# A change to a kernel

A Trainium2 kernel in raw Bass for eight cores. Each change is traced through the code before it is run; then its result is given, and at the end why.

## The inputs

From the reference program:

~~~python
D_MODEL = 1024
BATCH = 1
SEQ = 2048
DEPTH = 1
N_MIXERS = 3
D_FF = 4 * D_MODEL
RMS_EPS = 1e-6
NEG_INF = -1e30
NUM_BUCKETS = 32
REL_MAX_DISTANCE = 2048
DA_HEAD_DIM = 64
DA_HEADS = D_MODEL // (2 * DA_HEAD_DIM)
DA_Q_BLOCK = 128
LRU_WIDTH = D_MODEL
LRU_BLOCK_WIDTH = 256
LRU_BLOCKS = LRU_WIDTH // LRU_BLOCK_WIDTH
CONV_WIDTH = 4
LRU_C = 8.0
DIL_HEAD_DIM = 64
DIL_HEADS = D_MODEL // DIL_HEAD_DIM
DIL_PATTERNS = ((128, 1), (512, 4), (2048, 16))
DIL_GROUPS = len(DIL_PATTERNS)
BAND_BLOCK = 128
N_BIAS_COLS = 2 * DA_HEADS
kernel_name = 'hybrid_diffattn_rglru_dilated_adaln'
_drawn_inputs = setup_inputs
def setup_inputs(seed: int = 0) -> dict:
    key = jax.random.key(seed)
    ks = iter(jax.random.split(key, 40))
    n_a = len(range(0, DEPTH, N_MIXERS))
    n_b = len(range(1, DEPTH, N_MIXERS))
    n_c = len(range(2, DEPTH, N_MIXERS))
    D, W = D_MODEL, LRU_WIDTH
    def nrm(shape, scale):
        return jax.random.normal(next(ks), shape, jnp.float32) * scale
    def gain(shape):
        return 1.0 + nrm(shape, 0.05)
    inp = {}
    inp['x'] = nrm((BATCH, SEQ, D), 1.0)
    inp['c'] = nrm((BATCH, D), 1.0)
    inp['rel_bias'] = nrm((NUM_BUCKETS, N_BIAS_COLS), 0.5)
    inp['w_ada'] = nrm((DEPTH, D, 6 * D), 0.5 * D ** -0.5)
    inp['b_ada'] = nrm((DEPTH, 6 * D), 0.02)
    inp['norm_mix'] = gain((DEPTH, D))
    inp['norm_mlp'] = gain((DEPTH, D))
    inp['mlp_w1'] = nrm((DEPTH, D, D_FF), D ** -0.5)
    inp['mlp_w2'] = nrm((DEPTH, D_FF, D), D_FF ** -0.5)
    inp['da_w_qkv'] = nrm((n_a, D, 3 * D), D ** -0.5)
    inp['da_w_o'] = nrm((n_a, D, D), D ** -0.5)
    inp['da_q_gain'] = gain((n_a, DA_HEAD_DIM))
    inp['da_k_gain'] = gain((n_a, DA_HEAD_DIM))
    inp['da_lam_q1'] = nrm((n_a, DA_HEAD_DIM), 0.1)
    inp['da_lam_k1'] = nrm((n_a, DA_HEAD_DIM), 0.1)
    inp['da_lam_q2'] = nrm((n_a, DA_HEAD_DIM), 0.1)
    inp['da_lam_k2'] = nrm((n_a, DA_HEAD_DIM), 0.1)
    inp['da_sub_gain'] = gain((n_a, 2 * DA_HEAD_DIM))
    inp['lru_w_in'] = nrm((n_b, D, 2 * W), D ** -0.5)
    inp['lru_conv_w'] = nrm((n_b, CONV_WIDTH, W), CONV_WIDTH ** -0.5)
    inp['lru_conv_b'] = nrm((n_b, W), 0.02)
    inp['lru_w_x'] = nrm((n_b, LRU_BLOCKS, LRU_BLOCK_WIDTH, LRU_BLOCK_WIDTH), LRU_BLOCK_WIDTH ** -0.5)
    inp['lru_b_x'] = nrm((n_b, W), 0.02)
    inp['lru_w_a'] = nrm((n_b, LRU_BLOCKS, LRU_BLOCK_WIDTH, LRU_BLOCK_WIDTH), LRU_BLOCK_WIDTH ** -0.5)
    inp['lru_b_a'] = nrm((n_b, W), 0.02)
    a_c = jax.random.uniform(next(ks), (n_b, W), jnp.float32, minval=0.9, maxval=0.999)
    a0 = a_c ** (1.0 / LRU_C)
    inp['lru_a_param'] = jnp.log(a0) - jnp.log1p(-a0)
    inp['lru_w_out'] = nrm((n_b, W, D), W ** -0.5)
    inp['dil_w_qkv'] = nrm((n_c, D, DIL_GROUPS * 3 * D), D ** -0.5)
    inp['dil_w_o'] = nrm((n_c, D, D), D ** -0.5)
    inp['dil_q_gain'] = gain((n_c, DIL_HEAD_DIM))
    inp['dil_k_gain'] = gain((n_c, DIL_HEAD_DIM))
    return inp
def setup_inputs(seed=0):
    import zlib
    import numpy as np
    out = dict(_drawn_inputs(seed))
    spreads = {}
    factors = {'norm_mix': 8.0,
     'da_q_gain': 8.0,
     'da_k_gain': 8.0,
     'da_lam_q1': 8.0,
     'da_lam_k1': 28.46,
     'da_lam_q2': 8.0,
     'da_lam_k2': 8.0,
     'da_sub_gain': 4.732,
     'norm_mlp': 3.26}
    for name, (base, spread) in spreads.items():
        noise = np.random.default_rng([zlib.crc32(name.encode()), seed]).standard_normal(out[name].shape)
        drawn = base * np.exp(spread * noise) if base else spread * noise
        out[name] = __import__('jax').numpy.asarray(drawn.astype(out[name].dtype))
    for name, factor in factors.items():
        out[name] = (out[name] * factor).astype(out[name].dtype)
    return out
~~~

## The kernel

This version passes the check below. Parts that the changes do not touch are left out, as marked.

~~~python
import itertools
import math
from contextlib import ExitStack
import concourse.bass as bass
import numpy as np
from concourse import mybir
F32 = mybir.dt.float32
F32R = mybir.dt.float32r
ALU = mybir.AluOpType
ACT = mybir.ActivationFunctionType
CORES = 8
P = 128
# ... lines 13 to 18 left out
BANK = 512
# ... lines 20 to 156 left out
def keep_busy(nc, keep, ps, n):
    for _ in range(n):
        nc.tensor.matmul(ps, keep.ones[:], keep.ident[:], start=True, stop=True)
def project(nc, ins, keep, scr, shared):
# ... lines 161 to 206 left out
    with ExitStack() as ctx:
# ... lines 208 to 245 left out
        ps_t = [pb(f"ps_q{i}", [P, BANK]) for i in range(2)]
# ... lines 247 to 343 left out
        with nc.Block() as block:
# ... lines 345 to 450 left out
            def _(act):
# ... lines 452 to 467 left out
                def bias_row(n):
                    w = min(BANK, DIAG - n * BANK)
                    act.wait_ge(row_mm, n + 1)
                    nc.scalar.copy(row[:, n * BANK:n * BANK + w], ps_t[n % 2][0:2 * HEADS, 0:w]).then_inc(row_ok, 1)
# ... lines 472 to 493 left out
                def x_deviations(n):
                    act.wait_ge(root_mm, n + 1)
                    at = slice(n * GN, n * GN + GN) if n < GROUPS else slice(TOKENS, TOKENS + TILES)
                    nc.scalar.activation(root[:, at], ps_t[0][:, at], ACT.Sqrt, bias=keep.eps[:], scale=1.0 / D
# ... lines 498 to 511 left out
                def gained(u):
# ... lines 513 to 515 left out
                    nc.scalar.activation(done[:, u.n % 2], ps_t[u.of_kind % 2][:], ACT.Copy, scale=gain[:]
# ... lines 517 to 569 left out
                for u in units[TOKENS - 1:]:
# ... lines 571 to 592 left out
                    if u.n == LAST_V + 5:
                        act.wait_ge(lam_mm, 1)
                        nc.scalar.activation(lam[:, 2:4], ps_b[:, 0:2], ACT.Exp).then_inc(exp_a, 1)
                        nc.scalar.copy(kn[0:6 * DB, 0:P], ps_t[0][0:6 * DB, 0:P]).then_inc(exp_a, 1)
# ... lines 597 to 829 left out
            def _(pe):
                def bias_row(n):
# ... lines 832 to 835 left out
                    for part, r in enumerate((rel_hi, rel_lo)):
                        mm = nc.tensor.matmul(ps_t[n % 2][0:2 * HEADS, 0:w], r[:], hot_r[:, n % 2, 0:w],
# ... lines 838 to 862 left out
                def square_sums(g):
# ... lines 864 to 866 left out
                    for k in range(GN):
                        at = g * GN + k
                        mm = nc.tensor.matmul(ps_t[0][:, at:at + 1], summed(g)[:, k * P:(k + 1) * P], keep.one[:],
                                              start=True, stop=True)
                    mm.then_inc(root_mm, 1)
                def own_square_sums():
                    pe.wait_ge(own_ok, GROUPS)
                    pe.wait_ge(xsd_ok, GROUPS)
                    for t in range(TILES):
                        at = TOKENS + t
                        mm = nc.tensor.matmul(ps_t[0][:, at:at + 1], own_sum[:, t], keep.one[:], start=True, stop=True)
                    mm.then_inc(root_mm, 1)
                def gates_and_lambda():
                    pe.wait_ge(mod_d, 6)
                    pe.wait_ge(qk_ok, units[LAST_V - 1].of_kind + 1)
                    nc.tensor.transpose(ps_t[0][0:6 * DB, 0:P], keep.mod[:], keep.ident[:])
# ... lines 883 to 930 left out
                def transposes(u):
# ... lines 932 to 937 left out
                    for k in range(BANK // P):
                        at = slice(k * P, (k + 1) * P)
                        mm = nc.tensor.transpose(ps_t[u.of_kind % 2][:, at], kn[:, at], square)
# ... lines 941 to 951 left out
                keep_busy(nc, keep, ps_t[0][:, 0:P], 8)
# ... lines 953 to 989 left out
def attend(nc, ins, keep, scr, shared, ahead, o_all, dens):
    KB = S // P
    KC = S // BANK
    QB = BANK // P
    CH = [(1, c) for c in range(KC)] + [(0, c) for c in range(HALF // BANK)]
    WEIGHTS = [(t, c) for c in range(HALF // BANK) for t in (1, 0)] + [(1, c) for c in range(HALF // BANK, KC)]
    LAST = {c: n for n, (t, c) in enumerate(WEIGHTS)}
    N = len(CH)
    T1 = KC
    STEPS = HEADS * N
    AHEAD = 2
    BEHIND = N + 1
# ... lines 1002 to 1008 left out
    assert SUMS_AT > BEHIND + ROOT_HEADS * N - 1 + VAR_AT
    WO_HI_AT = [STEPS - 5, STEPS - 4]
    WO_LO_AT = [STEPS - 4, STEPS - 3]
    def stored_values(eng):
        for i in range(2):
            eng.wait_ge(shared.done_out[i], 16 * (len(projection_units()) // 2))
    def head_at(n, after):
        h = (n - after) // N - 1
        return [h] if (n - after) % N == 0 and 0 <= h < HEADS else []
# ... lines 1018 to 1023 left out
    with ExitStack() as ctx:
# ... lines 1025 to 1032 left out
        low = sb("low", [P, 2, 2, N])
# ... lines 1034 to 1037 left out
        ps_t = [pb(f"ps_t{i}", [P, BANK]) for i in range(2)]
# ... lines 1039 to 1065 left out
        with nc.Block() as block:
            @block.sync
            def _(sp):
                def load_qk(h):
                    if h >= 2:
                        sp.wait_ge(s_mm, N * (h - 1))
                    shared.load_q(sp, scr, h)
                    shared.load_k(sp, scr, h)
                def load_bias(h):
                    if h >= 2:
                        sp.wait_ge(add_ok, 2 * N * (h - 1))
                    shared.load_bias(sp, scr, h)
                def load_wo(half):
                    sp.wait_ge(add_ok, 2 * N * (HEADS - 1 + half))
                    for h in range(HALF_HEADS):
                        sp.dma_start(shared.wo_raw[half][:, h], wo_v[half * HALF_HEADS + h]
                                     ).then_inc(shared.wo_in[half * HALF_HEADS + h], 16)
                def load_v(h):
                    for half in range(2):
                        if h >= 2:
                            sp.wait_ge(pv_mm, KC * (h - 2) + KC // 2 * (half + 1))
                        shared.load_v(sp, scr, h, half)
                stored_values(sp)
                load_v(1)
                load_qk(2)
                for h in range(1, HEADS):
                    if h + 1 < HEADS:
                        load_bias(h + 1)
                    if h == HEADS - 1:
                        load_wo(0)
                    if h > 1:
                        load_v(h)
                    if h + 2 < HEADS:
                        load_qk(h + 2)
                load_wo(1)
                sp.wait_ge(shared.gates_out, 2 * 16)
                for n, gate in enumerate((shared.gate1, ahead.gate2)):
                    sp.dma_start(gate[:], scr.gates[n:n + 1].to_broadcast([P, D])).then_inc(shared.gates_in, 16)
            @block.tensor
            def _(pe):
                def scores(n):
                    h, i = divmod(n, N)
                    tile, c = CH[i]
                    if i == 0:
                        pe.wait_ge(q_in[h % 2], 16 * (h // 2 + 1))
                        pe.wait_ge(k_in[h % 2], 16 * (h // 2 + 1))
                    if n >= 2:
                        pe.wait_ge(add_ok, 2 * (n - 1))
                    cols = slice(tile * P, (tile + 1) * P)
                    keys = slice(c * BANK, (c + 1) * BANK)
                    for m in range(2):
                        at = slice(m * HD, (m + 1) * HD)
                        mm = nc.tensor.matmul(ps_s[n % 2][:, m], q[at, h % 2, cols], shared.k[h % 2][at, keys],
                                              start=True, stop=True)
                    mm.then_inc(s_mm, 1)
                def transposes(n):
                    h, i = divmod(n, N)
                    pe.wait_ge(comb_ok, n + 1)
                    if n >= 2:
                        pe.wait_ge(p_ok, n - 1)
                    tile, c = WEIGHTS[i]
                    start = place(tile, c).start
                    for k in range(QB):
                        at = start + k * P
                        rows = seen(tile, c * QB + k)
                        mm = nc.tensor.transpose(ps_t[n % 2][:, k * P:k * P + rows],
                                                 sc[0:rows, h % 2, 0, at:at + P], keep.ident[0:rows, 0:rows])
                    mm.then_inc(t_mm, 1)
                def values(n):
                    h, i = divmod(n, N)
                    c = WEIGHTS[i][1]
                    if LAST[c] != i:
                        return
                    pe.wait_ge(p_ok, n + 1)
                    pe.wait_ge(v_in[h % 2][c // (KC // 2)], 16 * (h // 2 + 1))
                    if h >= 2 and c == 0:
                        pe.wait_ge(var_out, h - 1)
                    for kb in range(c * QB, (c + 1) * QB):
                        cols = slice(0, OWN - kb * (P // CORES))
                        mm = nc.tensor.matmul(ps_o[h % 2][:, cols], shared.values_of(h)[:, kb], p[:, kb, cols], start=(kb == 0),
                                              stop=(kb == KB - 1))
                    mm.then_inc(pv_mm, 1)
                def mean_square(h):
                    pe.wait_ge(osq_ok, h + 1)
                    for t in range(TILES):
                        mm = nc.tensor.matmul(ps_o[h % 2][:, t:t + 1], o_sq[:, t * P:(t + 1) * P], keep.mean_e[:], start=True,
                                              stop=True)
                    mm.then_inc(var_mm, 1)
                def spread_roots():
# ... lines 1155 to 1162 stand in the diff
                    n = s - BEHIND
                    if 0 <= n < STEPS:
                        transposes(n)
                    if s + AHEAD < STEPS:
                        scores(s + AHEAD)
                    if LAG <= n < STEPS + LAG:
                        values(n - LAG)
                    for h in head_at(n, MEAN_AT):
                        mean_square(h)
                    if s == SPREAD_AT:
                        spread_roots()
                        keep_busy(nc, keep, ps_s[1][:, 0, 0:P], 8)
            @block.scalar
            def _(act):
                def exponential(h, tile, m):
                    i1 = T1 if tile else N
                    act.wait_ge(add_ok, 2 * (h * N + i1))
                    s = sc[:, h % 2, m, 0:S] if tile else sc[:, h % 2, m, S:S + HALF]
                    total = den1[:, h % 2, tile:tile + 1] if m else dens[:, tile, h:h + 1]
                    nc.scalar.activation(s, s, ACT.Exp, bias=low[:, h % 2, m, i1 - 1:i1], scale=-1.0,
                                         accum_out=total).then_inc(exp_ok, 1)
                def weights(n):
                    h, i = divmod(n, N)
                    tile, c = WEIGHTS[i]
                    act.wait_ge(t_mm, n + 1)
                    if h:
                        act.wait_ge(pv_mm, KC * (h - 1) + c + 1)
                    rows, at = seen(tile, c * QB), (TILES - 1 - tile) * P
                    nc.scalar.copy(p[:, c * QB:(c + 1) * QB, at:at + rows],
                                   ps_t[n % 2][:].rearrange("p (k q) -> p k q", q=P)[:, :, 0:rows]).then_inc(p_ok, 1)
                def output(h):
                    act.wait_ge(pv_mm, KC * (h + 1))
                    for t in range(TILES):
                        at = (TILES - 1 - t) * P
                        a = nc.scalar.copy(o_all[:, h, t * P:(t + 1) * P], ps_o[h % 2][:, at:at + P])
                    a.then_inc(o_ok, 1)
                def square(h):
                    act.wait_ge(o_ok, h + 1)
                    if h:
                        act.wait_ge(var_mm, h)
                    nc.scalar.activation(o_sq[:], o_all[:, h], ACT.Square).then_inc(osq_ok, 1)
                def variance(h):
                    act.wait_ge(var_mm, h + 1)
                    nc.scalar.copy(shared.var[:, h], ps_o[h % 2][:, 0:TILES]).then_inc(var_out, 1)
                def output_weights_hi(h):
                    act.wait_ge(shared.wo_in[h], 16)
                    act.wait_ge(s_mm, N * (HEADS - 1))
                    nc.scalar.copy(shared.wo_part(0, h), shared.wo_raw[0][:, h]).then_inc(wohi_ok, 1)
                def roots():
                    act.wait_ge(var_ok, 1)
                    nc.scalar.activation(shared.var[:, rooted], shared.var[:, rooted], ACT.Sqrt).then_inc(osd_ok, 1)
                def normed_hi():
                    act.wait_ge(on_ok, 1)
                    nc.scalar.copy(head_cols(shared.o_hi, 0), head_cols(o_all, 0)).then_inc(ohi_ok, 1)
                for s in range(END):
                    h, i = divmod(s, N)
                    if i == 0 and 0 < h <= HEADS:
                        exponential(h - 1, 0, 1)
                        exponential(h - 1, 0, 0)
                    if i >= T1 and h < HEADS:
                        exponential(h, 1, T1 + 1 - i)
                    n = s - BEHIND
                    if 0 <= n < STEPS:
                        weights(n)
                    for h in head_at(n, OUT_AT):
                        output(h)
                    for h in head_at(n, SQUARE_AT):
                        square(h)
                    for h in head_at(n, VAR_AT):
                        variance(h)
                    if s in WO_HI_AT:
                        output_weights_hi(WO_HI_AT.index(s))
                    if s == ROOTS_AT:
                        roots()
                    if s == NORM_LO_AT:
                        normed_hi()
            @block.gpsimd
            def _(pool):
                def output_weights_lo(h):
                    pool.wait_ge(wohi_ok, h + 1)
                    nc.gpsimd.tensor_tensor(shared.wo_part(1, h), shared.wo_raw[0][:, h], f32(shared.wo_part(0, h)),
                                            ALU.subtract).then_inc(wolo_ok, 1)
                for h in range(len(WO_LO_AT)):
                    output_weights_lo(h)
            @block.vector
            def _(dve):
                def add_bias(n, m):
                    h, i = divmod(n, N)
                    tile, c = CH[i]
                    if m == 1:
                        dve.wait_ge(s_mm, n + 1)
                        if i == 0:
                            dve.wait_ge(b_in[h % 2], 16 * (h // 2 + 1))
                        if h >= 2:
                            dve.wait_ge(t_mm, N * (h - 2) + WEIGHTS.index((tile, c)) + 1)
                    first = i in (0, T1)
                    if not first:
                        dve.wait_ge(add_ok, 2 * n - 1 + (1 - m))
                    x0 = (HALF if tile == 0 else 0) + c * BANK
                    nc.vector.tensor_tensor_reduce(sc[:, h % 2, m, place(tile, c)], ps_s[n % 2][:, m],
                                                   shared.bias[h % 2][:, m, x0:x0 + BANK], 1.0,
                                                   FAR if first else low[:, h % 2, m, i - 1:i], ALU.add, ALU.min,
                                                   low[:, h % 2, m, i:i + 1]).then_inc(add_ok, 1)
                def weigh(n):
                    h, i = divmod(n, N)
                    tile = WEIGHTS[i][0]
                    dve.wait_ge(exp_ok, 2 * (TILES * h + i) + 2)
                    nc.vector.reciprocal(coef[:, i, 0:1], den1[:, h % 2, tile:tile + 1]).then_inc(rec_ok, 1)
                def weigh_on(n):
                    h, i = divmod(n, N)
                    tile = WEIGHTS[i][0]
                    dve.wait_ge(rec_ok, TILES * h + i + 1)
                    nc.vector.scalar_tensor_tensor(out=coef[:, i, 1:2], in0=dens[:, tile, h:h + 1],
                                                   scalar=keep.neg_lambda[:], in1=coef[:, i, 0:1], op0=ALU.mult,
                                                   op1=ALU.mult).then_inc(coef_ok, 1)
                def combine(n):
                    h, i = divmod(n, N)
                    tile, c = WEIGHTS[i]
                    if i < TILES:
                        dve.wait_ge(coef_ok, TILES * h + i + 1)
                    a, b = sc[:, h % 2, 0, place(tile, c)], sc[:, h % 2, 1, place(tile, c)]
                    nc.vector.scalar_tensor_tensor(out=a, in0=b, scalar=coef[:, 1 - tile, 1:2], in1=a, op0=ALU.mult,
                                                   op1=ALU.add).then_inc(comb_ok, 1)
                def mean_squares():
                    den = dens[:].rearrange("p t h -> p h t")
                    nc.vector.scalar_tensor_tensor(out=shared.den_sq[:], in0=den, scalar=EPS, in1=den, op0=ALU.mult,
                                                   op1=ALU.mult).then_inc(den_ok, 1)
                    dve.wait_ge(den_ok, 1)
                    dve.wait_ge(var_out, ROOT_HEADS)
                    nc.vector.tensor_tensor(shared.var[:, rooted], shared.var[:, rooted], shared.den_sq[:, rooted], ALU.add
                                            ).then_inc(var_ok, 1)
                def root_reciprocals():
                    dve.wait_ge(osd_ok, 1)
                    nc.vector.reciprocal(shared.var[:, rooted], shared.var[:, rooted]).then_inc(ors_ok, 1)
                    dve.wait_ge(ors_ok, 1)
                    dve.wait_ge(t_mm, N * (HEADS - 1))
                def normed():
                    dve.wait_ge(rs_mm, 1)
                    o = head_cols(o_all, 0)
                    nc.vector.scalar_tensor_tensor(out=o, in0=o, scalar=keep.sub_gain[:], in1=ps_n, op0=ALU.mult,
                                                   op1=ALU.mult).then_inc(on_ok, 1)
                def normed_lo():
# ... lines 1305 to 1314 stand in the diff
                        weigh(n)
                    if s < STEPS:
                        add_bias(s, 0)
                    if first:
                        weigh_on(n)
                    if 0 <= n < STEPS:
                        combine(n)
                    if s == SUMS_AT:
                        mean_squares()
                    if s == DIAGONALS_AT:
                        root_reciprocals()
                        roots_as_diagonals(nc, keep, shared, 0).then_inc(odg_ok, 1)
                    if s == NORM_AT:
                        normed()
                    if s == NORM_LO_AT:
                        normed_lo()
def head_cols(a, g):
    return a[:, g * GH:(g + 1) * GH].rearrange("p h q -> p (h q)")
def roots_as_diagonals(nc, keep, shared, g):
    ident = keep.ident[:].rearrange("p (b n) -> p b n", b=1)
    roots = shared.var[:, g * GH:(g + 1) * GH].rearrange("p h t -> p (h t)").rearrange("p (b n) -> p b n", n=1)
    return nc.vector.tensor_tensor(shared.o_dg[:, g % 2].rearrange("p (b n) -> p b n", n=P),
                                   ident.to_broadcast([P, GH * TILES, P]), roots.to_broadcast([P, GH * TILES, P]), ALU.mult)
class Ahead:
    RAWS = 2
    def place(self, nc, ctx, ins):
        def sb(name, shape, dt=F32):
            return ctx.enter_context(nc.sbuf_tensor(name, shape, dt))
        def sem(name):
            return ctx.enter_context(nc.semaphore(name))
        self.w2_raw = sb("w2_raw", [P, self.RAWS, FB, D])
        self.h_hi = sb("h2_hi", [P, DB, OWN], F32R)
        self.h_lo = sb("h2_lo", [P, DB, OWN], F32R)
        self.w1_in = [sem(f"w1_in{i}") for i in range(self.RAWS)]
        self.w2_in = [sem(f"w2_in{i}") for i in range(self.RAWS)]
        self.w1hi_ok = sem("w1hi_ok")
        self.w1lo_ok = sem("w1lo_ok")
        self.w2hi_ok = sem("w2hi_ok")
        self.w2lo_ok = sem("w2lo_ok")
        self.w1_v = ins["mlp_w1"][0].rearrange("(b p) f -> p b f", p=P)
        self.w2_v = ins["mlp_w2"][0].rearrange("(b p) n -> p b n", p=P)
    def load_w1(self, sp, i):
        sp.dma_start(self.w1_raw[:, i % self.RAWS], self.w1_v[:, :, i * FC:(i + 1) * FC]).then_inc(
            self.w1_in[i % self.RAWS], 16)
    def load_w2(self, sp, i):
        sp.dma_start(self.w2_raw[:, i % self.RAWS], self.w2_v[:, i * FB:(i + 1) * FB]).then_inc(
            self.w2_in[i % self.RAWS], 16)
def mix(nc, keep, o_all, dens, shared, ins, ahead):
    GROUPS = HEADS // GH
    LAST = 5
    HB = DB // 2
    halves = [slice(n * BANK, (n + 1) * BANK) for n in range(D // BANK)]
    with ExitStack() as ctx:
        def sb(name, shape, dt=F32):
            return ctx.enter_context(nc.sbuf_tensor(name, shape, dt))
        def pb(name, shape):
            return ctx.enter_context(nc.psum_tensor(name, shape, F32))
        def sem(name):
            return ctx.enter_context(nc.semaphore(name))
        shared.wo_lo.append(sb("wo_lo1", [P, HALF_HEADS, D], F32R))
        hf = shared.hf
        xn, gy = shared.xn, shared.gy
        o_hi, o_lo = shared.o_hi, shared.o_lo
        gate1 = shared.gate1
        var = shared.var[:, HEADS - GH:]
        st = sb("st", [P, TILES, 2])
        ps_y = [pb(f"ps_y{t}", [P, D]) for t in range(TILES)]
        ps_n = [pb(f"ps_n{i}", [P, BANK]) for i in range(2)]
        ps_g = [pb(f"ps_g{i}", [P, BANK]) for i in range(2)]
        x_in = sem("xo_in")
        wohi_ok = sem("wohi1_ok")
        wolo_pool = sem("wolo_pool")
        wolo_dve = sem("wolo_dve")
        var_ok = sem("last_var_ok")
        osd_ok = sem("last_osd_ok")
        ors_ok = sem("last_ors_ok")
        odg_ok = sem("last_odg_ok")
        rs_mm = sem("last_rs_mm")
        on_ok = sem("last_on_ok")
        ohi_ok = sem("last_ohi_ok")
# ... lines 1395 to 1410 left out
        with nc.Block() as block:
# ... lines 1412 to 1549 left out
            def _(pe):
# ... lines 1551 to 1592 left out
                keep_busy(nc, keep, ps_n[0][:, 0:P], 10)
                transposes(1)
                keep_busy(nc, keep, ps_n[0][:, 0:P], 10)
# ... lines 1596 to 1736 left out
        keep = Persist(nc, ctx)
# ... lines 1738 to 1779 left out
~~~

## The check

Each version is built for the chip and then run in the instruction-level simulator with its race detector on. The run must end, and the outputs must be finite and agree with the reference within bounds. A version can fail by a data race, a semaphore race, a deadlock, NaN or inf, wrong values, a read of memory that it has not written, or a refusal by the build. The simulator fills memory that was never written with NaN and refuses most reads of bytes that still belong to an earlier tile. The race detector takes semaphore waits and drains, with what follows from them, as order. Queue order serves between TensorE's matmuls and transposes, except in the row-tile case below; on another engine it does not order a compute instruction's write after an earlier compute instruction's read, whatever the distance. It also counts as data races, when nothing orders them, two engines on one PSUM bank and 32-partition quadrant, reads included; two matmuls from different row tiles of one tiling mode into one bank and quadrant; and two Pool instructions in which different Q7 cores both read or both write the same 16 partitions, the cores being counted from each operand's start partition. A wait on an engine's compute instruction covers its earlier compute instructions. Most reads of SBUF or PSUM bytes last written under another tensor's name are refused, padding included.

## Change 1, to the kernel above

~~~diff
--- before.py
+++ after.py
@@ -1155,8 +1155,6 @@
                     pe.wait_ge(odg_ok, 1)
                     pe.wait_ge(add_ok, 2 * STEPS)
                     nc.tensor.matmul(ps_n, keep.ones[:], shared.o_dg[:, 0], start=True, stop=True).then_inc(rs_mm, 1)
-                for n in range(2 * QB):
-                    keep_busy(nc, keep, ps_t[n % 2][:, n // 2 * P:(n // 2 + 1) * P], 1)
                 for n in range(AHEAD):
                     scores(n)
                 for s in range(END):
@@ -1305,10 +1303,11 @@
                     dve.wait_ge(ohi_ok, 1)
                     nc.vector.tensor_tensor(head_cols(shared.o_lo, 0), head_cols(o_all, 0), f32(head_cols(shared.o_hi, 0)),
                                             ALU.subtract).then_inc(olo_ok, 1)
-                stored_values(dve)
                 for s in range(END):
                     n = s - BEHIND
                     first = 0 <= n < STEPS and n % N < TILES
+                    if s == N:
+                        stored_values(dve)
                     if s < STEPS:
                         add_bias(s, 1)
                     if first:
~~~

### Trace

1. The hunks.
 - Hunk one, in `attend` on TensorE, removes eight `keep_busy` calls. Each was one matmul into `ps_t[n % 2]`, columns `n // 2 * P` to `(n // 2 + 1) * P`.
 - Hunk two, on VectorE, moves `stored_values(dve)` from before the step loop to `s == N`. It concerns the waits on `shared.done_out[0]` and `[1]`, and the VectorE writes of steps 0 to N-1: `sc`, `low`.

2. Constants. `KC` is 2048/512 = 4, `QB` is 4, `KB` is 16. The visible use of `HALF // BANK` with `s = sc[..., S:S + HALF]` and two tiles of 128 own rows gives `HALF` = 1024, so `CH` is (1,0) to (1,3), (0,0), (0,1). Hence N = 6 and `BEHIND` = 7. `WEIGHTS` is (1,0), (0,0), (1,1), (0,1), (1,2), (1,3).

3. What the removed block wrote. For n = 0..7, n even went to `ps_t[0]` and n odd to `ps_t[1]`, with column blocks 0-127, 128-255, 256-383, 384-511. `keep.ones[:]` against `keep.ident[:]` fills 128 partitions. So both banks were wholly written under the names `ps_t0` and `ps_t1`. It had no semaphore, so no wait goes with it. Is it only clock warming? That depends on whether a later read covers more than the transposes write.

4. The reader. `weights(n)` takes `rows = seen(tile, c * QB)` once and copies `ps_t[n % 2][:].rearrange(...)[:, :, 0:rows]`: the same `rows` for all four blocks. The writer, `transposes(n)`, takes `rows = seen(tile, c * QB + k)` for each k and writes `ps_t[n % 2][:, k * P:k * P + rows]`. The two agree only if `seen` is constant over four key blocks.

5. The definition of `seen` is among the lines left out. Its values are bounded by `values`: `cols = slice(0, OWN - kb * (P // CORES))`, that is 256 - 16·kb, with tile 1 at `p` columns 0-127 and tile 0 at 128-255 (`at = (TILES - 1 - tile) * P`). So tile 0 has 128 - 16·kb useful rows for kb < 8, and tile 1 has 128 for kb < 8 and 256 - 16·kb after. A transpose that wrote one row count for all k would not need the argument `c * QB + k`.

6. By hand. n = 0 is (1,0): rows 128, 128, 128, 128, so `ps_t[0]` becomes full; the copy reads 128 of each and closes clean. n = 1 is (0,0): transposes write 128, 112, 96, 80 columns into `ps_t[1]`, which nothing in this block has written before. The copy reads 4 × 128. Columns 240-255, 352-383 and 464-511 of `ps_t1` are read unwritten.

7. Could other writes cover them? `project` wrote its PSUM under `ps_q0` and `ps_q1`; this copy's read of bytes last written under another tensor's name is refused, and bytes never written hold NaN. `scores` writes `ps_s`, `values` and `mean_square` write `ps_o`, and the `keep_busy` in the step loop uses `ps_s[1]` at `SPREAD_AT`, far later. `ps_n` in `attend` stands in left-out lines, but its matmul comes after `pe.wait_ge(add_ok, 2 * STEPS)`, long after n = 1. Nothing fills `ps_t1` columns 240-255 in time.

8. Would the gap matter to the numbers? `values` reads `p[:, kb, cols]` with kb = 1, `cols` 0:240, and the stale part is at 240-255, so the sums exclude it. The fault is therefore the read itself at `weights(1)`, not a wrong output.

9. A later trip: n = 2 is (1,1), rows 128 each, into `ps_t[0]`, full. n = 3 is (0,1) with 64, 48, 32, 16 into `ps_t[1]`; the copy reads 64 of each, all written by n = 1. n = 5, (1,3), is the same shape and also covered. Only n = 1 meets fresh columns.

10. Hunk two. Before s = 6 VectorE now runs `add_bias` for head 0: it writes `sc[:, 0]` and `low[:, 0]` without the `done_out` waits. Do those bytes overlay the staging tile `done` that store DMAs still read? The allocations of `sc` and `low`, and of `done`, are left out. At s = 6 the waits precede `add_bias(6, 1)`, the first write of `sc[:, 1]`, and also `weigh`/`combine` from s = 7. Whether `sc[:, 0]` overlaps stays undecided.

11. Deadlock from the move? `stored_values(sp)` waits on the same count, and the stores were issued in the earlier block, so the wait at s = 6 depends on nothing VectorE still has to do. Steps 0 to 5 need `s_mm`, `b_in` and `add_ok` only. ScalarE's `exponential(0, 1, 1)` at s = 4 waits for `add_ok` ≥ 8, given by steps 0-3. This closes.

12. Weighing. The moved wait may leave a race with store DMAs, but no printed line shows an overlap. The read in `weights(1)` of `ps_t1` columns that only the removed matmuls wrote occurs on every schedule, given the row counts of step 5. The forecast is a refused read of unwritten PSUM.

Verdict before the run: it reads memory that it has not written, or goes out of bounds (chance of passing: 4 in 100).

### Result

The version read memory that it had not written, or went out of bounds.

~~~text
RuntimeError: Attempt to read data for psum tensor ps_t1 (id: 12) accessed memory that's potentially conflicting with
  - ps_q1 (line 211, 
~~~

## Trying a fix

Steps 4, 6 and 7 found this: the message's ps_t1 bytes still belong to ps_q1. The repair makes each transpose as wide as the one row count that weights copies; sc holds written values in all 128 rows, and values never multiplies the extra columns.

~~~diff
--- before.py
+++ after.py
@@ -1128,5 +1128,5 @@
                     for k in range(QB):
                         at = start + k * P
-                        rows = seen(tile, c * QB + k)
+                        rows = seen(tile, c * QB)
                         mm = nc.tensor.transpose(ps_t[n % 2][:, k * P:k * P + rows],
                                                  sc[0:rows, h % 2, 0, at:at + P], keep.ident[0:rows, 0:rows])
~~~

All four column blocks of ps_t1 are now written as wide as the copy reads them, from rows that VectorE and ScalarE have already filled with finite values. Counts and waits stay as they are, and the wider transposes stay inside one bank. The remaining risk is the moved stored_values(dve): if sc or low of head 0 overlays the staging tile of the stores, a race could now show. No printed line shows such an overlap. Chance of passing: 77 in 100.

The patched version passed the check.

The run confirms that matching widths clear the refused read (not run on a chip). The patch cures it: every column that `weights` copies is now written by `transposes` from `sc`. The change is kept whole, no wait is added, and what is given up is the narrower transposes wherever `seen` falls within a chunk. The moved `stored_values(dve)` raised no report, but no run tested it alone.

## Why change 1 failed

Rule, from the check: most reads of SBUF or PSUM bytes last written under another tensor's name are refused, even of bytes nobody uses. Before the change, the startup `keep_busy` loop filled both banks under the `ps_t` names, ahead of the first transposes on the same TensorE queue. `values` reads only `p[:, kb, cols]`, which leaves out the extra columns, so by the code a chip's sums would not change.

The trace in hindsight. Steps 6 and 7 decided it. Step 12's "columns that only the removed matmuls wrote" and "unwritten PSUM" hold only for the name `ps_t1`: by the message those bytes conflict with an earlier tensor of `project`. Step 9 is false in "Only n = 1 meets fresh columns": N = 6 is even, so `ps_t[1]` serves (0,0), (0,1), (1,3) in every head, and without a fix n = 7, 13 and so on read the same unfilled columns; n = 1 is merely first. Step 2's `HALF` = 1024 and step 5's row counts were inferred, as `HALF` and `seen` are left out. Step 11's claim that the stores were issued in the earlier block also rests on left-out lines. Step 10 left `stored_values(dve)` at `s == N` undecided: the patched version keeps that move and the simulator reported no race.

To carry over. Before removing warm-up matmuls, compare the width each later copy reads from their PSUM bank with the width its real writers fill. A dummy write may be the only one that reaches some of those columns under that tensor's name.
